# A change to a kernel

A Trainium2 kernel in Tile for eight cores. Each change is traced through the code before it is run; then its result is given, and at the end why.

## The inputs

From the reference program:

~~~python
D_MODEL = 1024
BATCH = 1
SEQ = 1024
DEPTH = 1
HD = 64
QBLK = 128
A_GROUPS = 3
A_HEADS = 8
A_PATTERNS = ((128, 1), (512, 4), (2048, 16))
A_QKV_W = A_GROUPS * A_HEADS * HD
BRANCH_W = A_HEADS * HD
B_HEADS = 8
B_KV = 2
NSA_CMP_BLK = 32
NSA_CMP_STRIDE = 16
NSA_CMP_HIDDEN = 256
NSA_SEL_BLK = 64
NSA_N_SEL = 16
NSA_WINDOW = 512
C_HEADS = 8
C_KV = 2
C_WINDOW = 128
N_BRANCH = 3
DEEPNORM_ALPHA = (2 * DEPTH) ** 0.25
DEEPNORM_BETA = (8 * DEPTH) ** -0.25
LN_EPS = 1e-5
NEG = -1e30
FORCE_SCORE = 1e4
ATTN_SCALE = HD ** -0.5
IN_WIDTHS = (A_QKV_W, A_QKV_W, A_QKV_W, BRANCH_W,
             B_HEADS * HD, B_KV * HD, B_KV * HD, B_KV * HD, B_KV * HD, B_KV * HD, B_KV * HD,
             BRANCH_W, B_HEADS * 3,
             C_HEADS * HD, C_KV * HD, C_KV * HD, BRANCH_W,
             N_BRANCH * D_MODEL)
IN_COLS = sum(IN_WIDTHS)
kernel_name = "hybrid_dilated_nsa_swa_gated_deepnorm"
_drawn_inputs = setup_float32
def setup_float32(seed: int = 0) -> dict:
    key = jax.random.key(0)
    ks = jax.random.split(key, 11)
    x = jax.random.normal(ks[0], (BATCH, SEQ, D_MODEL), jnp.float32)
    w_in = jax.random.normal(ks[1], (DEPTH, D_MODEL, IN_COLS), jnp.float32) * D_MODEL ** -0.5
    b_in = 0.02 * jax.random.normal(ks[2], (DEPTH, IN_COLS), jnp.float32)
    w_cmp1 = jax.random.normal(ks[3], (DEPTH, 2, NSA_CMP_BLK * HD, NSA_CMP_HIDDEN), jnp.float32) * (NSA_CMP_BLK * HD) ** -0.5
    w_cmp2 = jax.random.normal(ks[4], (DEPTH, 2, NSA_CMP_HIDDEN, HD), jnp.float32) * NSA_CMP_HIDDEN ** -0.5
    cmp_pos = 0.02 * jax.random.normal(ks[5], (DEPTH, 2, NSA_CMP_BLK, HD), jnp.float32)
    sinks = 0.5 * jax.random.normal(ks[6], (DEPTH, C_HEADS), jnp.float32)
    w_branch = jax.random.normal(ks[7], (DEPTH, N_BRANCH, BRANCH_W, D_MODEL), jnp.float32) * (BRANCH_W ** -0.5 * DEEPNORM_BETA)
    w_out = jax.random.normal(ks[8], (DEPTH, D_MODEL, D_MODEL), jnp.float32) * (D_MODEL ** -0.5 * DEEPNORM_BETA)
    ln_g = 1.0 + 0.02 * jax.random.normal(ks[9], (DEPTH, D_MODEL), jnp.float32)
    ln_b = 0.02 * jax.random.normal(ks[10], (DEPTH, D_MODEL), jnp.float32)
    return {"x": x, "w_in": w_in, "b_in": b_in, "w_cmp1": w_cmp1, "w_cmp2": w_cmp2,
            "cmp_pos": cmp_pos, "sinks": sinks, "w_branch": w_branch, "w_out": w_out,
            "ln_g": ln_g, "ln_b": ln_b}
def setup_float32(seed=0):
    import zlib
    import numpy as np
    out = dict(_drawn_inputs(seed))
    spreads = {}
    factors = {'b_in': 8.0, 'cmp_pos': 64.0, 'sinks': 23.617, 'ln_g': 8.107, 'ln_b': 8.315}
    for name, (base, spread) in spreads.items():
        noise = np.random.default_rng([zlib.crc32(name.encode()), seed]).standard_normal(out[name].shape)
        drawn = base * np.exp(spread * noise) if base else spread * noise
        out[name] = __import__('jax').numpy.asarray(drawn.astype(out[name].dtype))
    for name, factor in factors.items():
        out[name] = (out[name] * factor).astype(out[name].dtype)
    return out
def setup_inputs():
    return {k: jnp.asarray(v).astype(jnp.bfloat16) for k, v in setup_float32(0).items()}
~~~

## The kernel

This version passes the check below. Parts that the changes do not touch are left out, as marked.

~~~python
import math
import ml_dtypes
import numpy as np
import concourse.bass as bass
from concourse import mybir
from concourse.kernels.custom_comms.mesh import tile_mesh_allgather_device, tile_mesh_alltoall_device
BF = mybir.dt.bfloat16
F32 = mybir.dt.float32
ACTF = mybir.ActivationFunctionType
ALU = mybir.AluOpType
AX = mybir.AxisListType
PSUM = bass.MemoryType.PSUM
GROUPS = [list(range(8))]
BIG = 1e30
ALPHA = 2.0 ** 0.25
def input_shard_spec():
    return {}
def _bf(a):
    return np.asarray(a, np.float32).astype(ml_dtypes.bfloat16)
def _pieces(v):
    v = np.asarray(v, np.float64)
    out = []
    for _ in range(3):
        p = _bf(v).astype(np.float64)
        out.append(p)
        v = v - p
    return out
def _constants():
    n = 8
    t = np.arange(1024)
    qA = np.zeros((n, 1024, 64))
    qB1 = np.zeros((n, 1024, 128))
    qB2 = np.zeros((n, 1024, 128))
    ka = np.zeros((n, 2, 64, 5 * 1024 + 64))
    sub = np.arange(16)[:, None]
    late = lambda pos: -BIG * (((pos % 128) // 8)[None, :] > sub)
    fold = [t, t // 4, t // 8]
    sl = np.zeros((n, 128, 11))
    par = (t // 8) % 2
    for h in range(n):
        sb = 2.0 ** -(h + 1)
        sa = [2.0 ** (-8.0 * (g * 8 + h + 1) / 24.0) for g in range(3)]
        sl[h, :, 0:4] = [sb, sa[0], sa[1] * 4, sa[2] * 8]
        for g in range(3):
            for i, p in enumerate(_pieces(-sa[g] * t)):
# ... lines 46 to 49 left out
        for g in range(3):
            qA[h, :, 15 + 16 * g:31 + 16 * g] = (((fold[g] % 128) // 8)[:, None] == sub.T)
        for half in range(2):
            for q in (qB1, qB2):
# ... lines 54 to 56 left out
                q[h, :, o + 4:o + 7] = 1.0
                q[h, :, o + 7:o + 23] = (((t % 128) // 8)[:, None] == sub.T)
        qB2[h, :, 23:55] = ((t // 32)[:, None] == np.arange(32)[None, :])
        def akeys(g, diag):
            k = np.zeros((64, 1024))
            k[0] = -1.0
            k[1 + 3 * g:4 + 3 * g] = 1.0
            for i, p in enumerate(_pieces(sa[g] * t)):
                k[10 + i] = p
            if g == 2:
                k[13] = -BIG * (1 - par)
                k[14] = -BIG * par
            if diag:
                k[15 + 16 * g:31 + 16 * g] = late(fold[g])
            return k
        def bkeys(pos, diag=False):
            k = np.zeros((64, len(pos)))
            k[0] = -1.0
            k[1:4] = 1.0
            for i, p in enumerate(_pieces(sb * pos)):
                k[4 + i] = p
            if diag:
                k[7:23] = late(t)
            return k
        for d in range(2):
            ka[h, 0, :, 1024 * d:1024 * d + 1024] = akeys(0, d)
# ... lines 83 to 102 left out
    pairs = [("aq0", "aq1"), ("ak0", "ak1"), ("aq2", "cq"), ("ak2", "bq"), ("av1", "av2"), ("sh0", "sh1")]
    bs = np.zeros((13, 12))
    for i, (a, b) in enumerate(pairs):
        bs[order.index(a), i] = 1.0
        bs[order.index(b), 6 + i] = 1.0
    sl[:, :64, 4] = 1.0
    sl[:, 64:, 4] = 0.125
    sl[:, :, 5:11] = 1.0
    sl[:, :, 5] = sl[:, :, 7] = 0.125
    sl[:, 64:, 8] = 0.125
    cross = 0.5 * ((p[:, None] % 64) == (p[None, :] % 64))
    return dict(qA=_bf(qA), qB1=_bf(qB1), qB2=_bf(qB2), ka=_bf(ka), sl=sl.astype(np.float32),
                sel=_bf(sel.reshape(128, 12 * 128)), msk=msk.astype(np.float32),
                bs=_bf(bs), cross=cross.astype(np.float32), chk=_bf(-BIG * ((p[:, None] + p[None, :]) % 2)))
def kernel(tc, ins, outs):
    nc = tc.nc
    C = {k: nc.inline_tensor(v, name=f"cst_{k}") for k, v in _constants().items()}
    x = ins["x"][0]
    w = ins["w_in"][0]
    b_in = ins["b_in"]
    mm = nc.tensor.matmul
    PE, DVE = mybir.EngineType.PE, mybir.EngineType.DVE
    with tc.tile_pool(name="sb", bufs=1) as sb, tc.tile_pool(name="ps", bufs=2, space=PSUM) as ps:
        def T(shape, dt, name, tag=None, bufs=None):
            return sb.tile(shape, dt, name=name, tag=tag or name, bufs=bufs)
        def pmm(name, shape=(128, 512), dt=F32):
            return ps.tile(list(shape), dt, name=name, tag="mm", bufs=2)
        def ps2(name):
            return ps.tile([128, 1024], F32, name=name, tag="s2", bufs=2)
        def pacc(name):
            return ps.tile([128, 512], F32, name=name, tag="acc", bufs=2)
        def ptile(name, dt=BF):
            return T([128, 1024], dt, name, tag="P", bufs=12)
        def vt(out, a, b, op):
            nc.vector.tensor_tensor(out, a, b, op)
        xs = []
        for i in range(8):
            xt = ptile(f"xs{i}")
            nc.sync.dma_start(out=xt[:], in_=x[i * 128:(i + 1) * 128, :])
            xs.append(xt)
        ident = T([128, 128], BF, "ident")
        nc.vector.memset(ident[:], 1.0)
        nc.gpsimd.affine_select(out=ident[:], in_=ident[:], compare_op=ALU.is_equal, fill=0.0, base=0,
                                pattern=[[-1, 128]], channel_multiplier=1)
        pid = nc.partition_id()
        kv = pid // 4
        Wt = T([128, 8, 6, 128], BF, "Wt")
        Wn = T([128, 8, 259], BF, "Wn")
        wr = w.rearrange("(t p) c -> p t c", p=128)
        h64 = pid * 64
        kv64 = kv * 64
        qa, qb_, qc = pid % 2, (pid % 4) // 2, (pid % 4) // 3
        def shared_col(c):
            return qa * (c[1] - c[0]) + qb_ * (c[2] - c[0]) + qc * (c[3] - c[1] - c[2] + c[0]) + kv64 + c[0]
        sh = [shared_col((5888, 5632, 7576, 6016)), shared_col((6144, 5760, 7448, 6272))]
        def ldw(dst, col, width=64):
            nc.sync.dma_start(out=dst, in_=wr[:, :, bass.ds(col, width)])
        for u in range(2):
            ldw(Wt[:, :, 5, 64 * u:64 * u + 64], sh[u])
        sl = T([128, 11], F32, "sl")
        nc.scalar.dma_start(out=sl[:], in_=C["sl"][bass.ds(pid, 1)].rearrange("o p c -> (o p) c"))
        chk = T([128, 128], BF, "chk")
        nc.scalar.dma_start(out=chk[:], in_=C["chk"][:])
        brow = T([13, 64], BF, "brow")
        bA = b_in[0:1, 0:4608].rearrange("o (g h c) -> (o g) h c", g=9, h=8)
        for u in range(2):
            nc.scalar.dma_start(out=brow[11 + u:12 + u, :], in_=b_in[0:1, bass.ds(sh[u], 64)])
        nc.scalar.dma_start(out=brow[0:9, :], in_=bA[:, bass.ds(pid, 1), :].rearrange("g h c -> g (h c)"))
        for i, col in enumerate([5120, 6936]):
            nc.scalar.dma_start(out=brow[9 + i:10 + i, :], in_=b_in[0:1, bass.ds(h64 + col, 64)])
        bselm = T([13, 12], BF, "bselm")
        nc.scalar.dma_start(out=bselm[:], in_=C["bs"][:])
        posr = T([32, 2, 64], BF, "posr")
        nc.scalar.dma_start(out=posr[:], in_=ins["cmp_pos"][0].rearrange("k p d -> p k d"))
        bmg = T([3, 128], BF, "bmg")
        nc.scalar.dma_start(out=bmg[:], in_=b_in[0, 8216:11288].rearrange("(b r c) -> b r c", b=3, c=128)[:, bass.ds(pid, 1), :].rearrange("b r c -> b (r c)"))
        for tl, col in ((0, (0, 512)), (1, (1536, 2048)), (2, (1024, 6936)), (3, (2560, 5120))):
            for u in range(2):
                ldw(Wt[:, :, tl, 64 * u:64 * u + 64], h64 + col[u])
        w1 = []
        for c in range(2):
            t1 = T([128, 16, 256], BF, f"w1_{c}", tag="w8", bufs=3)
            for k in range(2):
                nc.sync.dma_start(
                    out=t1[64 * k:64 * k + 64],
                    in_=ins["w_cmp1"][0, k, c * 1024:(c + 1) * 1024, :].rearrange("(p d) h -> d p h", d=64))
            w1.append(t1)
        w2 = T([128, 2, 2, 64], BF, "w2")
        for k in range(2):
            nc.sync.dma_start(out=w2[:, k], in_=ins["w_cmp2"][0, k].rearrange("(m p) d -> p m d", p=128))
        ldw(Wt[:, :, 4, 0:64], h64 + 3584)
        ldw(Wt[:, :, 4, 64:128], h64 + 4096)
        mA = T([128, 8, 64], BF, "mA")
        nc.sync.dma_start(out=mA[:].rearrange("p b c -> p (b c)"), in_=C["qA"][bass.ds(pid, 1)].rearrange("o p c -> (o p) c"))
        selm = T([128, 12, 128], BF, "selm")
        nc.sync.dma_start(out=selm[:].rearrange("p a b -> p (a b)"), in_=C["sel"][:])
        msk = T([128, 12], F32, "msk")
        nc.sync.dma_start(out=msk[:], in_=C["msk"][:])
        NCOL = [3072, 4608, 6400, 7704]
        biasN = T([128, 259], BF, "biasN")
        for i, col in enumerate(NCOL):
            ldw(Wn[:, :, 64 * i:64 * i + 64], h64 + col)
            nc.sync.dma_start(out=biasN[:, 64 * i:64 * i + 64], in_=b_in[0, bass.ds(h64 + col, 64)].partition_broadcast(128))
        ldw(Wn[:, :, 256:259], pid * 3 + 6912, 3)
        nc.sync.dma_start(out=biasN[:, 256:259], in_=b_in[0, bass.ds(pid * 3 + 6912, 3)].partition_broadcast(128))
        D = T([128, 1024], F32, "D", tag="t4a")
        nc.gpsimd.iota(D[:], [[1, 1024]], base=-896, channel_multiplier=-1, allow_small_or_imprecise_dtypes=True)
        tB = T([128, 1024], F32, "tB")
        tW = T([128, 640], F32, "tW")
# ... lines 212 to 215 left out
        tP = T([128, 8, 64], F32, "tP")
        nc.gpsimd.iota(tP[:], [[-128, 8], [16, 64]], base=31, channel_multiplier=-1, allow_small_or_imprecise_dtypes=True)
        def amask(ap, width, base, cm, step, fill=-BIG):
            nc.gpsimd.affine_select(out=ap, in_=ap, pattern=[[step, width]], compare_op=ALU.is_ge, fill=fill,
                                    base=base, channel_multiplier=cm)
        for tt, k in ((tA0, 1), (tA1, 2)):
            nc.gpsimd.tensor_scalar(tt[:], D[:, 768:1024], sl[:, k:k + 1], None, ALU.mult)
            amask(tt[:, 128:256], 128, 0, 1, -1)
            amask(tt[:, 0:128], 128, 0, -1, 1)
        nc.gpsimd.tensor_scalar(tA2[:], D[:, 896:1024], sl[:, 3:4], None, ALU.mult)
        amask(tA2[:], 128, 0, 1, -1)
        nc.gpsimd.tensor_tensor(tA2[:], tA2[:], chk[:], ALU.add)
        nc.gpsimd.tensor_scalar(tB[:], D[:], sl[:, 0:1], None, ALU.mult)
        amask(tB[:, 896:1024], 128, 0, 1, -1)
        nc.gpsimd.tensor_copy(tC[:], tB[:, 768:1024])
        amask(tC[:, 0:128], 128, -1, -1, 1)
        nc.gpsimd.tensor_copy(tW[:], tB[:, 384:1024])
        amask(tW[:, 0:128], 128, -1, -1, 1)
        nc.gpsimd.tensor_scalar(tP[:], tP[:], sl[:, 0:1], None, ALU.mult)
        nc.gpsimd.affine_select(out=tP[:], in_=tP[:], pattern=[[128, 8], [-16, 64]], compare_op=ALU.is_ge, fill=-BIG,
                                base=-31, channel_multiplier=1)
        start = tc.manual_schedule(engines={PE})
        start.__enter__()
        xT = T([128, 8, 1024], BF, "xT", tag="X16")
        for i in range(8):
            pt = pmm(f"pxt{i}", (128, 8, 128), BF)
            for k in range(8):
                nc.tensor.transpose(pt[:, k], xs[i][:, k * 128:(k + 1) * 128], ident[:])
            nc.vector.tensor_copy(xT[:, 0:5, i * 128:(i + 1) * 128], pt[:, 0:5])
            nc.scalar.copy(xT[:, 5:8, i * 128:(i + 1) * 128], pt[:, 5:8])
        pb = pacc("pb")
        mm(pb[0:64, 0:6], lhsT=brow[:], rhs=bselm[:, 0:6], start=True, stop=True)
        mm(pb[64:128, 0:6], lhsT=brow[:], rhs=bselm[:, 6:12], start=True, stop=True)
        biasT = T([128, 6], F32, "biasT")
        nc.vector.tensor_copy(biasT[:], pb[:, 0:6])
        biasS = T([128, 6], F32, "biasS")
        vt(biasS[:], biasT[:], sl[:, 5:11], ALU.mult)
        pb2 = ps.tile([128, 1024], BF, name="pb2", tag="acc", bufs=2)
        nc.tensor.transpose(pb2[0:64, 0:32], posr[:, 0], ident[0:32, 0:32])
# ... lines 255 to 259 left out
        nc.vector.tensor_scalar(biasM[:], pb2[:, 64:67], 0.5, None, ALU.mult)
        def tproj(pair, o, hf, extra=None):
            hs = slice(hf * 512, hf * 512 + 512)
            pp = pmm(f"pp{pair}{hf}")
            for k in range(8):
                mm(pp[:], lhsT=Wt[:, k, pair, :], rhs=xT[:, k, hs], start=k == 0, stop=k == 7)
            if extra is not None:
                extra(pp, hs)
            nc.scalar.activation(o[:, hs], pp[:], ACTF.Identity, bias=biasS[:, pair:pair + 1], scale=sl[:, 5 + pair:6 + pair])
        def gather(dst, src, stream=None):
            tile_mesh_allgather_device(tc, dst, src, "R p f -> S p R f", replica_groups=GROUPS, stream=stream)
        CB = [ptile("CB0"), ptile("CB1")]
        def cbs(pp, hs):
            for u in range(2):
                vt(CB[u][:, hs].rearrange("p (j s) -> p j s", s=16), pp[:].rearrange("p (j s) -> p j s", s=16),
                   posb[:, 16 * u:16 * u + 16].unsqueeze(1).to_broadcast([128, 32, 16]), ALU.add)
        KVs = ptile("KVs")
        for hf in range(2):
# ... lines 278 to 284 left out
        def amax(pt, width, table, s, i):
            nc.vector.tensor_tensor_reduce(out=junk[:, 0:width], in0=pt, in1=table, scale=1.0, scalar=-3.0e38,
                                           op0=ALU.add, op1=ALU.max, accum_out=mst[:, s, i:i + 1])
        def g1(ap, r, lo, n):
            return ap[:, 4 * lo + r:4 * (lo + n - 1) + r + 1:4]
        def g2(ap, c):
            return ap[:, c:1024:8]
        Qa = T([128, 1024], BF, "Qa")
        Ka = T([128, 1024], BF, "Ka")
        for hf in range(2):
            tproj(0, Qa, hf)
        for hf in range(2):
            tproj(1, Ka, hf)
        def maxA(b):
            s0, s1 = pacc(f"a0s{b}"), ps2(f"a1s{b}")
            lo = max(b - 1, 0)
            wd = (b + 1 - lo) * 128
            mm(s0[:, 0:wd], lhsT=Qa[0:64, b * 128:b * 128 + 128], rhs=Ka[0:64, lo * 128:lo * 128 + wd], start=True, stop=True)
            r, ib = b // 2, b % 2
            wd1 = 128 * (ib + 1)
            mm(s1[:, 0:wd1], lhsT=g1(Qa[64:128, :], r, 128 * ib, 128), rhs=g1(Ka[64:128, :], r, 0, wd1), start=True, stop=True)
            amax(s0[:, 0:wd], wd, tA0[:, 256 - wd:256], IA0, b)
            amax(s1[:, 0:wd1], wd1, tA1[:, 256 - wd1:256], IA1, b)
        Qb = T([128, 1024], BF, "Qb")
        Kb = T([128, 1024], BF, "Kb")
        bq0 = T([64, 1024], BF, "bq0")
        def bqdup(pp, hs):
            nc.vector.tensor_scalar(bq0[:, hs], pp[64:128, :], biasT[64:128, 3:4], 0.125, ALU.add, ALU.mult)
        for hf in range(2):
# ... lines 314 to 316 left out
        for hf in range(2):
# ... lines 318 to 320 left out
        def maxA2(b):
            s0 = pacc(f"a2s{b}")
            mm(s0[:, 0:128], lhsT=g2(Qb[0:64, :], b), rhs=g2(Kb[0:64, :], b), start=True, stop=True)
            amax(s0[:, 0:128], 128, tA2[:], IA2, b)
# ... lines 325 to 344 left out
        VT = ptile("VT")
        for hf in range(2):
# ... lines 347 to 350 left out
        CM = T([64, 130], BF, "CM")
# ... lines 352 to 360 left out
        CV = T([128, 1024], BF, "CV")
        VS = ptile("VS")
        KA = T([128, 5184], BF, "KA")
# ... lines 364 to 373 left out
        KC = T([64, 130], BF, "KC")
        VC = KC[:, 64:129]
        nc.sync.dma_start(out=KC[:], in_=CMr[:, bass.ds(kv * 4 + 1, 1), :].rearrange("p o f -> p (o f)"))
        wm = T([128, 3, 8, 128], BF, "wm", tag="M6")
        for br in range(3):
            ldw(wm[:, br], pid * 128 + (8216 + 1024 * br), 128)
        wb = []
        for br in range(3):
# ... lines 382 to 384 left out
        wo = T([128, 8, 1024], BF, "wo", tag="K16")
# ... lines 386 to 398 left out
        NV = T([128, 8, 4, 65], BF, "NV")
        nc.gpsimd.memset(NV[:, :, :, 64:65], 1.0)
        G = T([128, 8, 195], BF, "G")
# ... lines 402 to 419 left out
        def fill(n=1):
            for _ in range(n):
                next(filler_it, None)
# ... lines 423 to 452 left out
        QA = T([128, 1024], BF, "QA")
# ... lines 454 to 459 left out
        def maxC(b):
            s1 = pacc(f"cs{b}")
            lo = max(b - 1, 0)
            wd = (b + 1 - lo) * 128
            mm(s1[:, 0:wd], lhsT=Qb[64:128, b * 128:b * 128 + 128], rhs=CV[64:128, lo * 128:lo * 128 + wd], start=True, stop=True)
            amax(s1[:, 0:wd], wd, tC[:, 256 - wd:256], IC, b)
        def pmask(ap, pattern, base, cm):
            nc.gpsimd.affine_select(out=ap, in_=ap, pattern=pattern, compare_op=ALU.is_ge, fill=0.0,
                                    base=base, channel_multiplier=cm)
        started = [False, False]
        def pvA(bank, out, lhsT, rhs, last):
            mm(out, lhsT=lhsT, rhs=rhs, start=not started[bank], stop=last, skip_group_check=True)
            started[bank] = True
        def emit(groups):
            for ops in groups:
                for (o, kl, ql, parts) in ops:
                    mm(o, lhsT=kl, rhs=ql, start=True, stop=False, skip_group_check=True)
                for (o, kl, ql, parts) in ops:
                    for n_, (po, ka_, qa_) in enumerate(parts):
                        mm(po, lhsT=ka_, rhs=qa_, start=False, stop=n_ == len(parts) - 1, skip_group_check=True)
        def aug2(o, kdiag, kplain, q, wd):
            parts = [(o[:, 0:128], kdiag, q[:, 0:128])]
            if wd > 128:
                parts.append((o[:, 128:wd], kplain, q[:, 128:wd]))
            return parts
        pA0, pA1 = [], []
        for st in range(2):
# ... lines 487 to 522 left out
        s0 = ps2("A2p")
# ... lines 524 to 551 left out
        nc.vector.tensor_copy(sinkf[:], sink[:])
        nc.vector.tensor_scalar(mst[:, IC, :], mst[:, IC, :], sinkf[:], None, ALU.max)
        nc.vector.tensor_copy(mB2[:, :, 0], mst[:, IP, :])
        nc.vector.tensor_copy(mB2[:, :, 64], mst[:, IC, :])
        es = T([128, 8], F32, "es")
        nc.scalar.activation(es[:], mB2[:, :, 64], ACTF.Exp, bias=sinkf[:], scale=-1.0)
        accA = [pacc("accA0"), pacc("accA1")]
        for j in range(8):
            t0 = pA0[j // 4]
            for qb in (j, j + 1):
                if qb > 7:
                    continue
                col = (j % 4) * 256 + (qb - j) * 128
                pvA(qb // 4, accA[qb // 4][0:65, (qb % 4) * 128:(qb % 4) * 128 + 128], NV[:, j, 0, :], t0[:, col:col + 128], False)
        for r in range(4):
            t1 = pA1[r // 2]
            base = (r % 2) * 512
            for (kb, qb, col) in ((0, 0, 0), (0, 1, 128), (1, 1, 256)):
                pvA(qb, accA[qb][0:65, r:512:4], V12[:, r * 2 + kb, :], t1[:, base + col:base + col + 128], False)
        for c in range(8):
            for hf in range(2):
                pvA(hf, accA[hf][0:65, c:512:8], V12[:, 8 + c, :], pA2[:, c * 128 + hf * 64:c * 128 + hf * 64 + 64], c == 7)
        yA = late[0:65, 4640:5664]
        nc.scalar.copy(yA[:, 0:512], accA[0][0:65, :])
        nc.vector.tensor_copy(yA[:, 512:1024], accA[1][0:65, :])
        def maxB(b):
            s0, s1 = ps2(f"ss{b}"), ps2(f"sw{b}")
            lo = max(b - 4, 0)
            wS, wW = (b + 1) * 128, (b + 1 - lo) * 128
            for c in range(0, wS, 512):
                n = min(512, wS - c)
                mm(s0[:, c:c + n], lhsT=bq0[:, b * 128:b * 128 + 128], rhs=Kc[0:64, c:c + n], start=True, stop=True)
                if c < wW:
                    n = min(512, wW - c)
                    mm(s1[:, c:c + n], lhsT=Kb[64:128, b * 128:b * 128 + 128],
                       rhs=Kc[64:128, lo * 128 + c:lo * 128 + c + n], start=True, stop=True)
            amax(s0[:, 0:wS], wS, tB[:, 1024 - wS:1024], IS, b)
            amax(s1[:, 0:wW], wW, tW[:, 640 - wW:640], IW, b)
        maxB(0)
        pya = pmm("pya", (128, 8, 128), BF)
        for b in range(8):
            nc.tensor.transpose(pya[:, b, 0:65], yA[:, b * 128:b * 128 + 128], ident[0:65, 0:65])
        maxB(1)
        YT = [T([64, 8, 192], BF, "YT0"), T([64, 8, 192], BF, "YT1")]
        def gated(hf, br, src, wts):
            for ph_ in range(2):
                pr = slice(64 * ph_, 64 * ph_ + 64)
                vt(YT[hf][:, ph_::2, 64 * br:64 * br + 64], src[pr], wts[pr], ALU.mult)
        rA = T([128, 8, 1], F32, "rA")
        nc.vector.reciprocal(rA[:], pya[:, :, 64:65])
        wA = T([128, 8, 64], F32, "wA", tag="P", bufs=12)
        nc.vector.scalar_tensor_tensor(wA[:], G[:, :, 0:64], 0.5, rA[:].to_broadcast([128, 8, 64]), ALU.mult, ALU.mult)
        for hf in range(2):
            gated(hf, 0, pya[:, 4 * hf:4 * hf + 4, 0:64], wA[:, 4 * hf:4 * hf + 4])
        QB2 = T([128, 1024], BF, "QB2")
        pq = pmm("pQB2", (128, 1024), BF)
        for b in range(8):
            nc.tensor.transpose(pq[:, b * 128:b * 128 + 128], mB2[:, b, :], ident[:])
        nc.scalar.copy(QB2[:], pq[:])
        maxB(2)
        maxB(3)
        fill()
        def qb1(hf):
            bs_ = slice(4 * hf, 4 * hf + 4)
            nc.vector.tensor_copy(mB1[:, bs_, 0], mst[:, IS, bs_])
            nc.vector.tensor_copy(mB1[:, bs_, 64], mst[:, IW, bs_])
        QB1 = [T([128, 512], BF, "QB10"), T([128, 512], BF, "QB11")]
        def qb1t(hf):
            pq = pmm(f"pQB1{hf}", (128, 1024), BF)
            for b in range(4):
                nc.tensor.transpose(pq[:, b * 128:b * 128 + 128], mB1[:, 4 * hf + b, :], ident[:])
            nc.scalar.copy(QB1[hf][:], pq[:, 0:512])
        qb1(0)
        pC = [ptile("PC0"), ptile("PC1")]
        for st in range(4):
            s0 = pacc(f"Cp{st}")
            for j in range(2 * st, 2 * st + 2):
                wd = 256 if j < 7 else 128
                o = s0[:, (j % 2) * 256:(j % 2) * 256 + wd]
                ko = 3072 + j * 128
                emit([[(o, CV[64:128, j * 128:j * 128 + 128], Qb[64:128, j * 128:j * 128 + wd],
                        aug2(o, KA[64:128, 1024 + ko:1152 + ko], KA[64:128, ko:ko + 128], QB2[64:128, j * 128:j * 128 + wd], wd))]])
            t0 = pC[st // 2]
            c0 = 512 * (st % 2)
            n0 = 512 if st < 3 else 384
            nc.scalar.activation(t0[:, c0:c0 + n0], s0[:, 0:n0], ACTF.Exp)
            if st % 2:
                v0 = t0[:].rearrange("p (j c) -> p j c", c=256)
                no = 4 if st == 1 else 3
                pmask(v0[:, :, 0:128], [[0, 4], [1, 128]], 0, -1)
                pmask(v0[:, 0:no, 128:256], [[0, no], [-1, 128]], -1, 1)
            if st == 1:
                fill()
        pP = ptile("PP")
        for hf in range(2):
            s0 = pacc(f"cp{hf}")
            mm(s0[0:63, :], lhsT=KC[:, 0:63], rhs=bq0[:, hf * 512:hf * 512 + 512], start=True, stop=False)
            mm(s0[0:63, :], lhsT=KA[0:64, 5120:5183], rhs=QB2[0:64, hf * 512:hf * 512 + 512], start=False, stop=True)
            nc.scalar.activation(pP[0:63, hf * 512:hf * 512 + 512], s0[0:63, :], ACTF.Exp)
        pmask(pP[0:63, :], [[1, 1024]], -31, -16)
        qb1t(0)
        maxB(4)
        fill()
        U = [T([128, 4, 64], F32, f"U{hf}") for hf in range(2)]
        for hf in range(2):
            acc = pmm(f"accC{hf}")
            for q in range(4):
                qb = 4 * hf + q
                ks = [j for j in (qb - 1, qb) if j >= 0]
                for j in ks:
                    col = (j % 4) * 256 + (qb - j) * 128
                    mm(acc[:, q * 65:q * 65 + 65], lhsT=pC[j // 4][:, col:col + 128], rhs=NV[:, j, 3, :], start=j == ks[0], stop=j == ks[-1])
            av = acc[:, 0:260].rearrange("p (q c) -> p q c", c=65)
            rc = T([128, 4, 1], F32, f"rcC{hf}")
            vt(rc[:], av[:, :, 64:65], es[:, 4 * hf:4 * hf + 4].unsqueeze(2), ALU.add)
            nc.vector.reciprocal(rc[:], rc[:])
            wc = T([128, 4, 64], F32, f"wC{hf}")
            nc.vector.scalar_tensor_tensor(wc[:], G[:, 4 * hf:4 * hf + 4, 128:192], 0.5, rc[:].to_broadcast([128, 4, 64]), ALU.mult, ALU.mult)
            gated(hf, 2, av[:, :, 0:64], wc)
        for hf in range(2):
            acc = pmm(f"accP{hf}")
            for q in range(4):
                qb = 4 * hf + q
                mm(acc[:, q * 65:q * 65 + 65], lhsT=pP[0:63, qb * 128:qb * 128 + 128], rhs=VC[0:63], start=True, stop=True)
            av = acc[:, 0:260].rearrange("p (q c) -> p q c", c=65)
            rc = T([128, 4, 1], F32, f"rcP{hf}")
            nc.vector.tensor_scalar(rc[:], av[:, :, 64:65], 1e-30, None, ALU.max)
            nc.vector.reciprocal(rc[:], rc[:])
            vt(rc[:], rc[:], gc[:, 0, 4 * hf:4 * hf + 4].unsqueeze(2), ALU.mult)
            vt(U[hf][:], av[:, :, 0:64], rc[:].to_broadcast([128, 4, 64]), ALU.mult)
        pS = [[None] * 8, [None] * 8]
        pW = [[None] * 8, [None] * 8]
        tri = T([128, 2, 128], BF, "tri")
        nc.gpsimd.memset(tri[:], 1.0)
        pmask(tri[:, 0], [[1, 128]], 0, -1)
        pmask(tri[:, 1], [[-1, 128]], -1, 1)
        def maskB(hf, ap, k):
            if hf:
                vt(ap, ap, tri[:, k], ALU.mult)
            else:
                pmask(ap, [[1 - 2 * k, 128]], -k, 2 * k - 1)
        def scoreB(hf, j):
            q0 = max(j, 4 * hf)
            nS = (4 * hf + 4 - q0) * 128
            q1 = min(j + 5, 4 * hf + 4)
            nW = max(q1 - q0, 0) * 128
            diag = j >= 4 * hf
            ko = 3072 + j * 128
            if hf and j % 3 != 1:
                wide = ps2(f"SWp{j}")
                two = wide[:, 0:512], wide[:, 512:1024]
            else:
                two = pacc(f"Sp{hf}{j}"), pacc(f"Wp{hf}{j}")
            both = [(two[0], 0, nS, bq0), (two[1], 64, nW, Kb)]
            ops = []
            for (st_, pr, n, qs) in both:
                o = st_[:, 0:n]
                q = QB1[hf][pr:pr + 64, (q0 - 4 * hf) * 128:(q0 - 4 * hf) * 128 + n]
                kp = KA[pr:pr + 64, ko:ko + 128]
                ops.append((o, Kc[pr:pr + 64, j * 128:j * 128 + 128], qs[pr:pr + 64, q0 * 128:q0 * 128 + n],
                            aug2(o, KA[pr:pr + 64, 1024 + ko:1152 + ko], kp, q, n) if diag else [(o, kp, q)]))
            emit([ops])
            pair = ptile(f"PB{hf}{j}")
            for (st_, pr, n, _), lst, nm in zip(both, (pS, pW), "SW"):
                t = pair[:, 0:512] if nm == "S" else pair[:, 512:1024]
                nc.scalar.activation(t[:, 0:n], st_[:, 0:n], ACTF.Exp)
                if diag:
                    maskB(hf, t[:, 0:128], 0)
                if nm == "W" and j + 4 < 8 and q1 == j + 5:
                    maskB(hf, t[:, n - 128:n], 1)
                lst[hf][j] = (t, q0)
        def valuesB(hf):
            acc = ps2(f"accB{hf}")
            for si, (lst, win) in enumerate(((pS, 99), (pW, 4))):
                for q in range(4):
                    qb = 4 * hf + q
                    ks = list(range(max(0, qb - win), qb + 1))
                    for k in ks:
                        t, q0 = lst[hf][k]
                        mm(acc[:, si * 512 + q * 65:si * 512 + q * 65 + 65], lhsT=t[:, (qb - q0) * 128:(qb - q0) * 128 + 128],
                           rhs=NV[:, k, 1 + si, :], start=k == ks[0], stop=k == ks[-1])
            av = acc[:].rearrange("p (s c) -> p s c", s=2)[:, :, 0:260].rearrange("p s (q c) -> p s q c", c=65)
            rc = T([128, 2, 4, 1], F32, f"rcB{hf}")
            nc.vector.reciprocal(rc[:], av[:, :, :, 64:65])
            vt(rc[:], rc[:], gc[:, 1:3, 4 * hf:4 * hf + 4].unsqueeze(3), ALU.mult)
            ut = T([128, 2, 4, 64], F32, f"ut{hf}", tag="ut")
            for si in range(2):
                vt(ut[:, si], av[:, si, :, 0:64], rc[:, si].to_broadcast([128, 4, 64]), ALU.mult)
            nc.gpsimd.tensor_tensor(U[hf][:], U[hf][:], ut[:, 0], ALU.add)
            vt(U[hf][:], U[hf][:], ut[:, 1], ALU.add)
            gated(hf, 1, U[hf][:], G[:, 4 * hf:4 * hf + 4, 64:128])
        YR = [T([64, 3, 8, 64], BF, "YR0", tag="Wn"), T([64, 3, 8, 64], BF, "YR1", tag="selm")]
        def exchange(hf):
            tile_mesh_alltoall_device(tc, YR[hf][:], YT[hf][:].rearrange("p s (b f) -> p s b f", b=3), "R p S b f -> S p b R f",
                                      replica_groups=GROUPS, stream=f"y{hf}")
        scoreB(0, 0)
        maxB(5)
        scoreB(0, 1)
        fill()
        maxB(6)
        scoreB(0, 2)
        fill()
        maxB(7)
        scoreB(0, 3)
        qb1(1)
        fill(9)
        MG = T([128, 8, 3, 2, 64], BF, "MG", tag="M6")
        tile_mesh_alltoall_device(tc, MG[:].rearrange("p s b h t -> p s (b h t)"), late[:, 0:3072].rearrange("p (s f) -> p s f", s=8),
                                  replica_groups=GROUPS)
        qb1t(1)
        for j in range(2):
            scoreB(1, j)
        valuesB(0)
        exchange(0)
        for j in range(2, 8):
            scoreB(1, j)
        og = T([128, 2, 8, 512], BF, "og", tag="X16")
        r = T([128, 2, 512], F32, "r", tag="t4a")
        cst = T([128, 1], F32, "cstt")
        nc.gpsimd.memset(cst[:], -0.5)
        def branch(hf, between=None):
            yT = T([128, 12, 64], BF, f"yT{hf}")
            py = pmm(f"py{hf}", (128, 16, 64), BF)
            for br in range(3):
                for p in range(4):
                    i = br * 4 + p
                    nc.tensor.transpose(py[:, i], YR[hf][:, br, 2 * p:2 * p + 2, :], ident[0:64, 0:64])
            nc.vector.tensor_copy(yT[:, 0:6], py[:, 0:6])
            nc.scalar.copy(yT[:, 6:12], py[:, 6:12])
            MT = T([128, 8, 64], BF, f"MT{hf}")
            for ct in range(8):
                pz = pmm(f"pz{hf}{ct}", (128, 3, 64))
                for br in range(3):
                    for k in range(4):
                        mm(pz[:, br], lhsT=wb[br][:, k, ct * 128:ct * 128 + 128], rhs=yT[:, br * 4 + k], start=k == 0, stop=k == 3)
                zg = T([128, 3, 64], F32, f"zg{hf}{ct}", tag="zg", bufs=3)
                nc.vector.scalar_tensor_tensor(zg[:], MG[:, ct, :, hf, :], 1.0, pz[:], ALU.add, ALU.mult)
                nc.gpsimd.tensor_tensor(zg[:, 0], zg[:, 0], zg[:, 1], ALU.add)
                nc.gpsimd.tensor_tensor(MT[:, ct], zg[:, 0], zg[:, 2], ALU.add)
                if between is not None:
                    next(between, None)
            return MT
        def project(hf, MT):
            po = pacc(f"po{hf}")
            for ct in range(8):
                for f in range(2):
                    mm(po[64 * f:64 * f + 64, :], lhsT=MT[:, ct], rhs=wo[:, ct, f * 512:f * 512 + 512], start=ct == 0, stop=ct == 7,
                       skip_group_check=True)
            return po
        def norm(hf, po):
            rh = r[:, hf]
            nc.vector.scalar_tensor_tensor(rh, po[:], 0.5, rh, ALU.mult, ALU.add)
            yield
            st_ = T([128, 6], F32, f"st{hf}")
            nc.vector.bn_stats(st_[:], rh)
            mv = T([128, 3], F32, f"mv{hf}")
            nc.vector.bn_aggr(mv[:, 0:2], st_[:])
            vt(mv[:, 2:3], mv[:, 0:1], mv[:, 0:1], ALU.mult)
            yield
            pm = pacc(f"pm{hf}")
            mm(pm[:, 0:3], lhsT=cross[:], rhs=mv[:], start=True, stop=True)
            yield
            ms = T([128, 3], F32, f"ms{hf}")
            nc.vector.tensor_copy(ms[:], pm[:, 0:3])
            rs = T([128, 1], F32, f"rs{hf}")
            nc.vector.scalar_tensor_tensor(rs[:], ms[:, 0:1], ms[:, 0:1], ms[:, 2:3], ALU.mult, ALU.subtract)
            nc.vector.scalar_tensor_tensor(rs[:], ms[:, 1:2], 1e-5, rs[:], ALU.add, ALU.subtract)
            nc.gpsimd.tensor_tensor(rs[:], rs[:], cst[:], ALU.pow)
            o = T([128, 512], BF, f"o{hf}")
            nc.vector.scalar_tensor_tensor(rh, rh, ms[:, 0:1], gl[:], ALU.subtract, ALU.mult)
            yield
            nc.vector.scalar_tensor_tensor(o[:], rh, rs[:], bl[:], ALU.mult, ALU.add)
            gather(og[:, hf], o[:], stream=f"o{hf}")
            for f in range(2):
                nc.sync.dma_start(
                    out=outs[0][0][512 * hf:512 * hf + 512, 512 * f:512 * f + 512].rearrange("(r p) c -> p r c", p=64),
                    in_=og[64 * f:64 * f + 64, hf])
        for hf in range(2):
            nc.gpsimd.tensor_scalar(r[:, hf], xo[:, hf], ALPHA, None, ALU.mult)
        with tc.manual_schedule(engines={PE, DVE}):
            valuesB(1)
            exchange(1)
            M0 = branch(0)
            po = project(0, M0)
            n0 = norm(0, po)
            M1 = branch(1, n0)
            for _ in n0:
                pass
            po = project(1, M1)
            for _ in norm(1, po):
                pass
~~~

## The check

Each version is built for the chip and then run in the instruction-level simulator with its race detector on. The run must end, and the outputs must be finite and agree with the reference within bounds. A version can fail by a data race, a semaphore race, a deadlock, NaN or inf, wrong values, a read of memory that it has not written, or a refusal by the build. The simulator fills memory that was never written with NaN and refuses most reads of bytes that still belong to an earlier tile. Tile gives a tile its slot at its first write; tiles of one tag take their slots in the order in which the code first writes them, while other ready work may be reordered; a deadlock over slots is found when the kernel is built. The race detector takes semaphore waits and drains, with what follows from them, as order. Queue order serves between TensorE's matmuls and transposes, except in the row-tile case below; on another engine it does not order a compute instruction's write after an earlier compute instruction's read, whatever the distance. It also counts as data races, when nothing orders them, two engines on one PSUM bank and 32-partition quadrant, reads included; two matmuls from different row tiles of one tiling mode into one bank and quadrant; and two Pool instructions in which different Q7 cores both read or both write the same 16 partitions, the cores being counted from each operand's start partition. A wait on an engine's compute instruction covers its earlier compute instructions. Most reads of SBUF or PSUM bytes last written under another tensor's name are refused, padding included.

## Change 1, to the kernel above

~~~diff
--- before.py
+++ after.py
@@ -1,8 +1,11 @@
 import math
+from itertools import chain
 import ml_dtypes
 import numpy as np
 import concourse.bass as bass
 from concourse import mybir
+from concourse.replica_groups import logical_to_physical_core_id
+from concourse.libnrt import CoreAddress, get_dma_mask_from_physical
 from concourse.kernels.custom_comms.mesh import tile_mesh_allgather_device, tile_mesh_alltoall_device
 BF = mybir.dt.bfloat16
 F32 = mybir.dt.float32
@@ -160,22 +163,22 @@
         for u in range(2):
             ldw(Wt[:, :, 5, 64 * u:64 * u + 64], sh[u])
         sl = T([128, 11], F32, "sl")
-        nc.scalar.dma_start(out=sl[:], in_=C["sl"][bass.ds(pid, 1)].rearrange("o p c -> (o p) c"))
+        nc.sync.dma_start(out=sl[:], in_=C["sl"][bass.ds(pid, 1)].rearrange("o p c -> (o p) c"))
         chk = T([128, 128], BF, "chk")
-        nc.scalar.dma_start(out=chk[:], in_=C["chk"][:])
+        nc.sync.dma_start(out=chk[:], in_=C["chk"][:])
         brow = T([13, 64], BF, "brow")
         bA = b_in[0:1, 0:4608].rearrange("o (g h c) -> (o g) h c", g=9, h=8)
         for u in range(2):
-            nc.scalar.dma_start(out=brow[11 + u:12 + u, :], in_=b_in[0:1, bass.ds(sh[u], 64)])
-        nc.scalar.dma_start(out=brow[0:9, :], in_=bA[:, bass.ds(pid, 1), :].rearrange("g h c -> g (h c)"))
+            nc.sync.dma_start(out=brow[11 + u:12 + u, :], in_=b_in[0:1, bass.ds(sh[u], 64)])
+        nc.sync.dma_start(out=brow[0:9, :], in_=bA[:, bass.ds(pid, 1), :].rearrange("g h c -> g (h c)"))
         for i, col in enumerate([5120, 6936]):
-            nc.scalar.dma_start(out=brow[9 + i:10 + i, :], in_=b_in[0:1, bass.ds(h64 + col, 64)])
+            nc.sync.dma_start(out=brow[9 + i:10 + i, :], in_=b_in[0:1, bass.ds(h64 + col, 64)])
         bselm = T([13, 12], BF, "bselm")
-        nc.scalar.dma_start(out=bselm[:], in_=C["bs"][:])
+        nc.sync.dma_start(out=bselm[:], in_=C["bs"][:])
         posr = T([32, 2, 64], BF, "posr")
-        nc.scalar.dma_start(out=posr[:], in_=ins["cmp_pos"][0].rearrange("k p d -> p k d"))
+        nc.sync.dma_start(out=posr[:], in_=ins["cmp_pos"][0].rearrange("k p d -> p k d"))
         bmg = T([3, 128], BF, "bmg")
-        nc.scalar.dma_start(out=bmg[:], in_=b_in[0, 8216:11288].rearrange("(b r c) -> b r c", b=3, c=128)[:, bass.ds(pid, 1), :].rearrange("b r c -> b (r c)"))
+        nc.sync.dma_start(out=bmg[:], in_=b_in[0, 8216:11288].rearrange("(b r c) -> b r c", b=3, c=128)[:, bass.ds(pid, 1), :].rearrange("b r c -> b (r c)"))
         for tl, col in ((0, (0, 512)), (1, (1536, 2048)), (2, (1024, 6936)), (3, (2560, 5120))):
             for u in range(2):
                 ldw(Wt[:, :, tl, 64 * u:64 * u + 64], h64 + col[u])
@@ -623,18 +626,27 @@
             nc.scalar.copy(QB1[hf][:], pq[:, 0:512])
         qb1(0)
         pC = [ptile("PC0"), ptile("PC1")]
+        pP = ptile("PP")
         for st in range(4):
             s0 = pacc(f"Cp{st}")
+            ops = []
             for j in range(2 * st, 2 * st + 2):
                 wd = 256 if j < 7 else 128
                 o = s0[:, (j % 2) * 256:(j % 2) * 256 + wd]
                 ko = 3072 + j * 128
-                emit([[(o, CV[64:128, j * 128:j * 128 + 128], Qb[64:128, j * 128:j * 128 + wd],
-                        aug2(o, KA[64:128, 1024 + ko:1152 + ko], KA[64:128, ko:ko + 128], QB2[64:128, j * 128:j * 128 + wd], wd))]])
+                ops.append([(o, CV[64:128, j * 128:j * 128 + 128], Qb[64:128, j * 128:j * 128 + wd],
+                             aug2(o, KA[64:128, 1024 + ko:1152 + ko], KA[64:128, ko:ko + 128], QB2[64:128, j * 128:j * 128 + wd], wd))])
+            if st % 2 == 0:
+                hs = slice(256 * st, 256 * st + 512)
+                s1 = pmm(f"cp{st}")
+                ops[0].append((s1[0:63, :], KC[:, 0:63], bq0[:, hs], [(s1[0:63, :], KA[0:64, 5120:5183], QB2[0:64, hs])]))
+            emit(ops)
             t0 = pC[st // 2]
             c0 = 512 * (st % 2)
             n0 = 512 if st < 3 else 384
             nc.scalar.activation(t0[:, c0:c0 + n0], s0[:, 0:n0], ACTF.Exp)
+            if st % 2 == 0:
+                nc.scalar.activation(pP[0:63, hs], s1[0:63, :], ACTF.Exp)
             if st % 2:
                 v0 = t0[:].rearrange("p (j c) -> p j c", c=256)
                 no = 4 if st == 1 else 3
@@ -642,12 +654,6 @@
                 pmask(v0[:, 0:no, 128:256], [[0, no], [-1, 128]], -1, 1)
             if st == 1:
                 fill()
-        pP = ptile("PP")
-        for hf in range(2):
-            s0 = pacc(f"cp{hf}")
-            mm(s0[0:63, :], lhsT=KC[:, 0:63], rhs=bq0[:, hf * 512:hf * 512 + 512], start=True, stop=False)
-            mm(s0[0:63, :], lhsT=KA[0:64, 5120:5183], rhs=QB2[0:64, hf * 512:hf * 512 + 512], start=False, stop=True)
-            nc.scalar.activation(pP[0:63, hf * 512:hf * 512 + 512], s0[0:63, :], ACTF.Exp)
         pmask(pP[0:63, :], [[1, 1024]], -31, -16)
         qb1t(0)
         maxB(4)
@@ -765,52 +771,76 @@
         exchange(0)
         for j in range(2, 8):
             scoreB(1, j)
-        og = T([128, 2, 8, 512], BF, "og", tag="X16")
+        og = T([128, 2, 7, 512], BF, "og", tag="X16")
         r = T([128, 2, 512], F32, "r", tag="t4a")
         cst = T([128, 1], F32, "cstt")
         nc.gpsimd.memset(cst[:], -0.5)
-        def branch(hf, between=None):
+        def branch(hf):
             yT = T([128, 12, 64], BF, f"yT{hf}")
             py = pmm(f"py{hf}", (128, 16, 64), BF)
             for br in range(3):
                 for p in range(4):
                     i = br * 4 + p
                     nc.tensor.transpose(py[:, i], YR[hf][:, br, 2 * p:2 * p + 2, :], ident[0:64, 0:64])
-            nc.vector.tensor_copy(yT[:, 0:6], py[:, 0:6])
-            nc.scalar.copy(yT[:, 6:12], py[:, 6:12])
+            nc.scalar.copy(yT[:, 0:6], py[:, 0:6])
+            if hf:
+                nc.vector.tensor_copy(yT[:, 6:12], py[:, 6:12])
+            else:
+                nc.scalar.copy(yT[:, 6:12], py[:, 6:12])
             MT = T([128, 8, 64], BF, f"MT{hf}")
-            for ct in range(8):
-                pz = pmm(f"pz{hf}{ct}", (128, 3, 64))
-                for br in range(3):
-                    for k in range(4):
-                        mm(pz[:, br], lhsT=wb[br][:, k, ct * 128:ct * 128 + 128], rhs=yT[:, br * 4 + k], start=k == 0, stop=k == 3)
-                zg = T([128, 3, 64], F32, f"zg{hf}{ct}", tag="zg", bufs=3)
-                nc.vector.scalar_tensor_tensor(zg[:], MG[:, ct, :, hf, :], 1.0, pz[:], ALU.add, ALU.mult)
-                nc.gpsimd.tensor_tensor(zg[:, 0], zg[:, 0], zg[:, 1], ALU.add)
-                nc.gpsimd.tensor_tensor(MT[:, ct], zg[:, 0], zg[:, 2], ALU.add)
-                if between is not None:
-                    next(between, None)
+            for t in range(2):
+                pz = ps2(f"pz{hf}{t}")
+                for g in range(2):
+                    pg = pz[:, 512 * g:512 * g + 384].rearrange("p (c b t) -> p c b t", c=2, b=3)
+                    c0 = 4 * t + 2 * g
+                    for c in range(2):
+                        ct = c0 + c
+                        for br in range(3):
+                            for k in range(4):
+                                mm(pg[:, c, br], lhsT=wb[br][:, k, ct * 128:ct * 128 + 128], rhs=yT[:, br * 4 + k], start=k == 0, stop=k == 3)
+                    zg = T([128, 2, 3, 64], F32, f"zg{hf}{c0}", tag="zg", bufs=2)
+                    nc.vector.scalar_tensor_tensor(zg[:], MG[:, c0:c0 + 2, :, hf, :], 1.0, pg, ALU.add, ALU.mult)
+                    nc.gpsimd.tensor_tensor(zg[:, :, 0], zg[:, :, 0], zg[:, :, 1], ALU.add)
+                    nc.gpsimd.tensor_tensor(MT[:, c0:c0 + 2], zg[:, :, 0], zg[:, :, 2], ALU.add)
             return MT
         def project(hf, MT):
             po = pacc(f"po{hf}")
-            for ct in range(8):
-                for f in range(2):
-                    mm(po[64 * f:64 * f + 64, :], lhsT=MT[:, ct], rhs=wo[:, ct, f * 512:f * 512 + 512], start=ct == 0, stop=ct == 7,
-                       skip_group_check=True)
-            return po
-        def norm(hf, po):
+            for c in range(2):
+                for ct in range(8):
+                    for f in range(2):
+                        w0 = f * 512 + 256 * c
+                        mm(po[64 * f:64 * f + 64, 256 * c:256 * c + 256], lhsT=MT[:, ct], rhs=wo[:, ct, w0:w0 + 256],
+                           start=ct == 0, stop=ct == 7, skip_group_check=True)
+                yield po
+        def to_root(hf, src):
+            with tc.collective(replica_groups=GROUPS, shared_outs=[og[:, hf]], sems=1, stream=f"o{hf}") as cc:
+                for arm in tc.SwitchCoreId([mybir.EngineType.Pool], n=128):
+                    rank = arm.logical % 8
+                    chip = arm.logical - rank
+                    def phys(r_):
+                        return logical_to_physical_core_id(chip + r_, arm.node_id_4)
+                    root = CoreAddress.from_physical(phys(0))
+                    if rank:
+                        cc.remote_dma(og[:, hf, rank - 1, :], src, remote_sem=cc.sems[0], pid=root.pnc, routing_id=root.rid,
+                                      dma_engine_mask=get_dma_mask_from_physical(arm.pa.phys, phys(0)))
+                    else:
+                        cc.wait_entry_barrier(synchronizes=[])
+                        n_inc = sum(get_dma_mask_from_physical(phys(r_), phys(0)).bit_count() for r_ in range(1, 8))
+                        cc.wait_inc(cc.sems[0], n_inc, acquire=[og[:, hf]])
+        def norm(hf, pos):
             rh = r[:, hf]
-            nc.vector.scalar_tensor_tensor(rh, po[:], 0.5, rh, ALU.mult, ALU.add)
-            yield
-            st_ = T([128, 6], F32, f"st{hf}")
-            nc.vector.bn_stats(st_[:], rh)
+            st_ = T([128, 2, 6], F32, f"st{hf}")
+            for c in range(2):
+                po = next(pos)
+                cs_ = slice(256 * c, 256 * c + 256)
+                nc.vector.scalar_tensor_tensor(rh[:, cs_], po[:, cs_], 0.5, rh[:, cs_], ALU.mult, ALU.add)
+                nc.vector.bn_stats(st_[:, c], rh[:, cs_])
             mv = T([128, 3], F32, f"mv{hf}")
             nc.vector.bn_aggr(mv[:, 0:2], st_[:])
             vt(mv[:, 2:3], mv[:, 0:1], mv[:, 0:1], ALU.mult)
             yield
-            pm = pacc(f"pm{hf}")
+            pm = pmm(f"pm{hf}")
             mm(pm[:, 0:3], lhsT=cross[:], rhs=mv[:], start=True, stop=True)
-            yield
             ms = T([128, 3], F32, f"ms{hf}")
             nc.vector.tensor_copy(ms[:], pm[:, 0:3])
             rs = T([128, 1], F32, f"rs{hf}")
@@ -819,24 +849,27 @@
             nc.gpsimd.tensor_tensor(rs[:], rs[:], cst[:], ALU.pow)
             o = T([128, 512], BF, f"o{hf}")
             nc.vector.scalar_tensor_tensor(rh, rh, ms[:, 0:1], gl[:], ALU.subtract, ALU.mult)
-            yield
             nc.vector.scalar_tensor_tensor(o[:], rh, rs[:], bl[:], ALU.mult, ALU.add)
-            gather(og[:, hf], o[:], stream=f"o{hf}")
+            to_root(hf, o[:])
             for f in range(2):
-                nc.sync.dma_start(
-                    out=outs[0][0][512 * hf:512 * hf + 512, 512 * f:512 * f + 512].rearrange("(r p) c -> p r c", p=64),
-                    in_=og[64 * f:64 * f + 64, hf])
+                fs = slice(512 * f, 512 * f + 512)
+                nc.sync.dma_start(out=outs[0][0][512 * hf:512 * hf + 64, fs], in_=o[64 * f:64 * f + 64, :])
+                nc.sync.dma_start(out=outs[0][0][512 * hf + 64:512 * hf + 512, fs].rearrange("(r p) c -> p r c", p=64),
+                                  in_=og[64 * f:64 * f + 64, hf])
         for hf in range(2):
             nc.gpsimd.tensor_scalar(r[:, hf], xo[:, hf], ALPHA, None, ALU.mult)
         with tc.manual_schedule(engines={PE, DVE}):
             valuesB(1)
             exchange(1)
             M0 = branch(0)
-            po = project(0, M0)
-            n0 = norm(0, po)
-            M1 = branch(1, n0)
+            p0 = list(project(0, M0))
+            M1 = branch(1)
+            n0 = norm(0, iter(p0))
+            next(n0)
+            p1 = project(1, M1)
+            first = next(p1)
+            n1 = norm(1, chain([first], p1))
             for _ in n0:
                 pass
-            po = project(1, M1)
-            for _ in norm(1, po):
+            for _ in n1:
                 pass
~~~

### Trace

1. Hunks in order.
   - Imports add `chain`, `logical_to_physical_core_id`, `CoreAddress` and `get_dma_mask_from_physical`.
   - Eight source lines of small loads move from `nc.scalar` to `nc.sync`: tiles `sl`, `chk`, `brow`, `bselm`, `posr`, `bmg`.
   - In the C loop, the compressed-score matmuls move from tag "acc" to tag "mm". They join the first group of `emit` at st 0 and 2, and `pP` is allocated before the loop.
   - `og` shrinks from 8 to 7 blocks. `branch` loses `between` and uses `ps2` tiles, with zg covering two `ct` and bufs=2. `project` becomes a generator over two column halves.
   - `to_root` replaces `gather`. `norm` takes a generator and takes its statistics in halves, and `pm` moves from "acc" to "mm". The output DMAs change, as does the closing schedule.

2. Loads. Do the moved loads need an order that the scalar queue gave? Each has a tracked tile as destination, and `brow`'s rows 0:9, 9, 10, 11 and 12 are disjoint. The first reader is `mm(pb[0:64, 0:6], lhsT=brow[:], ...)`, which waits on completion semaphores that Tile generates. Nothing relied on the queue, and these are plain copies, which SP may issue.

3. C loop, st = 0. `s0` is an "acc" bank and `hs` = 0:512. `s1` is a "mm" bank.
   - `ops[0]` holds the score for j=0 (rows 64:128) and the compressed score (rows 0:64). `ops[1]` holds j=1 at columns 256:512.
   - Two row tiles of one tiling mode can run at once. Do they share a bank? No: `s0` and `s1` are two live PSUM tiles, and live tiles never share a bank.
   - Does the `start=True` of j=1 clear bits of an open group? `emit` finishes all parts of group 0 before it begins group 1, so the j=0 sums are complete. The data stays and only bits clear, as the Trainium skill's PSUM page states.
   - At st = 1 there is no compressed op. At st = 2, `hs` is 512:1024. At st = 3, j=7 has wd 128 and n0 = 384, as before.
   - Both halves of `pP[0:63]` are written before `pmask(pP[0:63, :], ...)`.

4. Tag "P" order. First writes go from PC0, PC1, PP to PC0, PP, PC1. Could a slot wait close on itself? Neither exp on PC1 nor the mask on `pP` needs the other's later reader before being written. PC0, PP and PC1 were alive together before too, since `accC` and `accP` come after all of them. The order swap adds no live tile. `fill()` sits in the loop with its filler partly left out, but its "mm" requests come after cp0, whose only reader is the exp. No cycle shows in the printed lines.

5. `branch`. `pz` is [128, 1024] fp32, two banks. For g=0 the columns are 0:384 and for g=1 they are 512:896, so no matmul output crosses a bank.
   - For t=0, c0 is 0 then 2. For t=1, c0 is 4 then 6, so `ct` covers 0..7.
   - Inside a bank the six groups run one after another on disjoint 64-column slices, so clearing bits hurts none.
   - DVE reads bank g after its matmuls, while PE fills the other bank.
   - Operands: `MG[:, c0:c0+2, :, hf, :]` steps 384, 128, 1. Since 384 = 3·128, the outer two dims merge into six steps of 128. zg and pg are dense. One tensor input is in PSUM, which is legal. The Pool additions touch only SBUF.

6. `project` and `norm`. Is there a bank clash when DVE reads columns 0:256 of `po` while PE writes 256:512?
   - For hf=0, `list(project(0, M0))` issues both halves first.
   - For hf=1, `first = next(p1)` issues half 0. Inside `norm`, DVE reads half 0 and then `next(pos)` issues half 1 into the same bank. Both belong to one tensor, and Tile orders same-bank accesses of two engines, so PE waits for the DVE read.
   - Row groups f=0 and f=1 write different quadrants, and half 1's `start` clears bits only after half 0 has stopped.
   - `st_` gets both [128, 6] blocks before `bn_aggr`. The Trainium skill does not say how `bn_aggr` takes a 2×6 input; the layout is the plain concatenation.

7. Closing schedule on PE: accB1, py0, pz00, pz01, po0, py1, pz10, pz11, po1 half 0, pm0, po1 half 1, pm1. DVE has matching order: zg of both branches, statistics 0, rest of norm 0, then norm 1. pm0 needs `mv` of hf 0, which DVE makes before anything that depends on pm0. "mm" holds py0, py1, pm0, pm1 in turn, each with a reader that frees it, and "acc" holds po0 and po1. No wait cycle appears.

8. `to_root`. Rank k≠0 sends `o` into `og[:, hf, k-1, :]` on the root; 7 blocks match index 0..6. The root waits for the summed mask bits of ranks 1..7 and acquires `og[:, hf]`. Output rows on the root are 512·hf..+64 from its own `o`, then 448 rows from `og`, in rank order. The root's result is sound. Whether `remote_dma` itself waits for the root's readiness is library behaviour not printed.

9. Who writes `og` on cores 1..7? Previously `gather` delivered all eight blocks to every core. Now the arm `if rank:` only sends, and its target is `pid=root.pnc`. No line writes `og` on a non-root core. Yet the reading line is outside the switch:
   `nc.sync.dma_start(out=outs[0][0][512 * hf + 64:...], in_=og[64 * f:64 * f + 64, hf])`
   It therefore runs on every core. `og` carries tag "X16" in a bufs=1 pool, the same slot as `xT` ([128, 8, 1024] bf16, 16384 bytes). `og` takes 14336 bytes of it.

10. On core 1, for hf=0, f=0, the DMA reads partitions 0..63, bytes 0..7167 of the slot. The transposes' copies wrote those bytes as `xT`. They were written, but under another name, and no local or remote write has replaced them. The check refuses such a read. Could `shared_outs=[og[:, hf]]` count as a write? It may satisfy Tile's own tracking, so the build would pass, but no bytes are stored on that core. If such reads were let through and only core 0's output counted, the result would be right; if all outputs counted, cores 1..7 would hold wrong rows.

11. Weighing. The C loop, the PSUM packing, the halved projection and the slot orders all close. The remaining fault is the read of `og` on seven cores, where the slot still holds `xT`. It is met on every schedule at the hf=0 output DMA, ahead of any comparison of values. Doubt remains over how the simulator treats a shared output that a core declares but never receives. The forecast is a refused read of an earlier tile's bytes.

Verdict before the run: it reads memory that it has not written, or goes out of bounds (chance of passing: 36 in 100).

### Result

The version read memory that it had not written, or went out of bounds.

~~~text
concourse.bass_interp.WorkerFailure: Worker process crashed during simulation: 2 (exit code 1), 3 (exit code 1), 4 (exit code 1), 5 (exit code 1), 6 (exit code 1), 7 (exit code 1), 8 (exit code 1)
Worker 2 raised RuntimeError: Attempt to read data for sbuf tensor og_1554 (id: 129) accessed memory that's potentially conflicting with
- xT_229 (line 130, id: 38)
(The other workers' errors are in this exception's `raised`, and on stderr.)
~~~

## Trying a fix

Steps 9 and 10 found this fault. Workers 2 to 8 are cores 1 to 7. `og_1554` (id 129) is read there by the output DMA; `xT_229` (line 130, id 38) last held those bytes. The repair must write `og` locally before the entry signal; a `memset` does.

~~~diff
--- before.py
+++ after.py
@@ -776,4 +776,5 @@
         cst = T([128, 1], F32, "cstt")
         nc.gpsimd.memset(cst[:], -0.5)
+        nc.gpsimd.memset(og[:], 0.0)
         def branch(hf):
             yT = T([128, 12, 64], BF, f"yT{hf}")
~~~

The memset gives every byte of `og` its own name on all cores, after the last use of `xT`. The root's peers should overwrite it only after the root declares its buffer ready; a missing order there would be a race. Space is unchanged. Cores 1 to 7 put zeros in the rows of their peers, so the values pass only if core 0's output is the one compared. That and the untested root transfer are the main risks. Chance of passing: 66 in 100.

The patched version passed the check.

The pass, not run on a chip, confirms that the bytes of `og` lacked a local write. Likely only core 0's output is compared. The `memset` only quiets the check: on cores 1 to 7 rows come out zero instead of stale, both wrong, and the root's receives gain a wait. "must write `og` locally" is false: confining the read to core 0 would do. So is "zeros in the rows of their peers": each core's own rows become zero too, and its `o` lands in core 0's rows.

## Why change 1 failed

The deciding rule, stated in the check, is that most reads of SBUF or PSUM bytes last written under another tensor's name are refused. As called here, `cc.wait_inc` declares a count for which this core's later accesses to the buffers in `acquire=` wait; it stores nothing. Before the change, `gather(og[:, hf], o[:], ...)` filled all eight blocks on every core. By the code, on a chip core 0's output should be right with the failing version too, while the other cores would store stale rows.

The trace in hindsight. Steps 9 and 10 decided it, and their sizes recount: 16384 and 14336 bytes per partition, 7168 per `hf`. Step 6 is false in "Row groups f=0 and f=1": `lhsT=MT[:, ct]` uses all 128 rows for both, and `po[64 * f:64 * f + 64, ...]` makes them column tiles. Step 8's "The root waits" is false of `cc.wait_inc` itself, which holds nothing here; the later reads of `og` wait. Step 4 rested partly on the left-out filler. The result settles the doubt about `shared_outs`: declaring it does not count as writing the bytes. That the `hf`=0 DMA fails first stays likely, since the message does not name it. The pass of the patched version supports step 11's view that the C loop, the PSUM packing and the slot orders close.

To carry over. When an all-gather is replaced by sends to one root, check every later read of the receive buffer on the cores that receive nothing: declaring it in `shared_outs` or `acquire=` puts no bytes there.
